# A change to a kernel

A Trainium2 kernel in raw Bass. Each change is traced through the code before it is run; then its result is given, and at the end why.

## The inputs

From the reference program:

~~~python
D_MODEL = 1024
BATCH = 1
SEQ = 256
DEPTH = 2
GRID_W = 64
CTX_LEN = 256
HEAD_DIM = 64
NA_HEADS = 8
NA_WIN_H = 8
NA_WIN_W = 16
GQA_Q_HEADS = 8
GQA_KV_HEADS = 2
GQA_REP = GQA_Q_HEADS // GQA_KV_HEADS
NA_WIDTH = NA_HEADS * HEAD_DIM
GQA_Q_WIDTH = GQA_Q_HEADS * HEAD_DIM
GQA_KV_WIDTH = GQA_KV_HEADS * HEAD_DIM
IN_SIZES = (NA_WIDTH, NA_WIDTH, NA_WIDTH, GQA_Q_WIDTH, GQA_KV_WIDTH, GQA_KV_WIDTH, D_MODEL, D_MODEL)
IN_COLS = sum(IN_SIZES)
IN_SPLITS = tuple(int(v) for v in np.cumsum(IN_SIZES)[:-1])
D_FF = -(-(8 * D_MODEL) // (3 * 256)) * 256
Q_BLOCK = 128
ROPE_THETA = 10000.0
EPS = 1e-6
SCALE = HEAD_DIM ** -0.5
CHUNK = 64
N_HEADS_FOX = 6
N_HEADS_SB = 5
N_HEADS_DSA = 5
W_FOX = N_HEADS_FOX * HEAD_DIM
W_SB = N_HEADS_SB * HEAD_DIM
W_DSA = N_HEADS_DSA * HEAD_DIM
KV_LATENT = 128
N_IDX_HEADS = 4
IDX_DIM = 64
TOPK_MAX = 256
ROPE_THETA_2 = 500000.0
ROPE_DIM = HEAD_DIM // 4
D_FF_2 = 2816
N_BRANCH = 3
_drawn_inputs = setup_inputs
def setup_inputs(seed=0):
    out = dict(first_inputs(seed))
    for name, value in second_inputs(seed + 1).items():
        if name != "x":
            out[name + "_2"] = value
    return out
def setup_inputs(seed=0):
    import zlib
    import numpy as np
    out = dict(_drawn_inputs(seed))
    spreads = {}
    factors = {'norm1': 4.241,
     'na_rpb': 4.119,
     'q_gain': 8.0,
     'k_gain': 7.967,
     'g_ffn1_2': 3.015,
     'g_kv_latent_2': 7.344,
     'g_idx_k_2': 4.015,
     'g_ffn2_2': 4.574,
     'g_final_2': 2.772}
    for name, (base, spread) in spreads.items():
        noise = np.random.default_rng([zlib.crc32(name.encode()), seed]).standard_normal(out[name].shape)
        drawn = base * np.exp(spread * noise) if base else spread * noise
        out[name] = __import__('jax').numpy.asarray(drawn.astype(out[name].dtype))
    for name, factor in factors.items():
        out[name] = (out[name] * factor).astype(out[name].dtype)
    return out
~~~

## The kernel

This version passes the check below. Parts that the changes do not touch are left out, as marked.

~~~python
import itertools
from contextlib import ExitStack
import concourse.bass as bass
import numpy as np
from concourse import mybir
F32 = mybir.dt.float32
F32R = mybir.dt.float32r
ALU = mybir.AluOpType
ACT = mybir.ActivationFunctionType
AX_X = mybir.AxisListType.X
P = 128
S = 256
D = 1024
KC = D // P
DH = 64
DEPTH = 2
# ... lines 17 to 27 left out
RING = 4
SLOT = 2048
# ... lines 30 to 115 left out
        self.slot, self.landed = n % RING, 0
        self.ahead = 0
class Plan:
    def __init__(self):
        self.items, self.pieces, self.splits = [], [], []
        self.full, self.taken, self.lin, self.counts = [0] * 8, [0] * 8, 0, {}
        self.in_slot, self.held = [0] * RING, None
    def add(self, kind, **kw):
        self.items.append(dict(kind=kind, **kw))
        return self.items[-1]
# ... lines 126 to 134 left out
    def piece(self, src, length, split=True):
        p = Piece(len(self.pieces), len(self.splits) if split else None, src, length)
        self.in_slot[p.slot] += 16 * len(p.srcs)
        p.landed = self.in_slot[p.slot]
# ... lines 139 to 143 left out
        self.counts[name] = self.counts.get(name, 0) + n
# ... lines 145 to 155 left out
def hybrid_kernel(nc, xt, vec_d, con_d, tables_d, rpb, w, out):
    with ExitStack() as ctx:
        def sb(name, n, kind=F32):
            return ctx.enter_context(nc.sbuf_tensor(name, [P, n], kind))
        def over(name, n, at, kind=F32R):
# ... lines 161 to 169 left out
        ring = [sb(f"ring{i}", SLOT) for i in range(RING)]
        w_hi = [sb(f"w_hi{i}", SLOT, F32R) for i in range(2)]
# ... lines 172 to 182 left out
        mod = [sb(f"mod{l}", 96) for l in range(DEPTH)]
        amp = [sb(f"amp{l}", 32) for l in range(DEPTH)]
# ... lines 185 to 201 left out
        nav, gv, y1 = arena[:, 7168:9216], arena[:, 9216:9728], arena[:, 9728:13824]
        mod_sum = arena[:, 11264:13312]
# ... lines 204 to 247 left out
        def v(name, at=0, n=1):
# ... lines 249 to 255 left out
        landed = [sem(f"slot{i}_landed") for i in range(RING)]
# ... lines 257 to 259 left out
        mod_acc, mod_sums = sem("mod_products_added"), sem("mod_rows_summed")
        psum_full = [sem(f"psum{i}_full") for i in range(8)]
        psum_taken = [sem(f"psum{i}_taken") for i in range(8)]
        piece_begun, w_hi_ready, w_lo_ready = sem("piece_begun"), sem("w_hi_ready"), sem("w_lo_ready")
        setup, silu_c_ready, amp_ready = sem("setup"), sem("silu_c_ready"), sem("amp_ready")
        x_done, squares, sq_added, rstd_ready = (sem(n) for n in ("x_done", "squares", "squares_added", "rstd_ready"))
# ... lines 266 to 282 left out
        plan = Plan()
        add, fill, linear, piece, count = plan.add, plan.fill, plan.linear, plan.piece, plan.count
# ... lines 285 to 303 left out
        def mod_rows(l, units):
# ... lines 305 to 312 left out
            for j, vecs in units:
                f = fill(MOD_BANK)
                for c in range(KC):
# ... lines 316 to 320 left out
                    if c % 4 == 3:
                        total = dict(j=j, half=half, vecs=vecs, f=f, acc=m["acc"], sums=None if half else count("mod_sums"))
                        to_sum.append(total)
                        for slot in (0, 1) if vecs == 2 else (half,):
                            summed_by[slot] = total
# ... lines 326 to 328 left out
        def mod_loads(l, js, bufs, after=None, src=mod_src):
            for i in range(KC * len(js)):
                k = len(loaded)
                loaded.append(dict(buf=bufs[k % 2], slot=k % 2, landed=16 * (k // 2 + 1)))
                yield add("mod_load", src=src(l, js[i // KC], i % KC), before=own[k - 2] if k > 1 else None,
                          after=after if i < 2 else None, **loaded[k])
        def some(unit, n):
            for _ in range(n):
                next(unit, None)
        def in_turn(unit, loads, n):
            for _ in range(n):
                next(unit, None)
                next(loads, None)
        def amps(l, which):
            add("amp", l=l, which=which, n=count("amp"))
        def sums(T, two=False):
            direct = dict(alone=turns_of[0] % 2, sq=plan.counts["squares"]) if last_alone[0] else {}
            return dict(T=T, two=two, added=plan.counts["sq_added"], f=fill(V_BANK), n=count("norm"), **direct)
        def spread(T, two=False):
            return dict(f2=fill(T_BANKS[0]), g=fill(T_BANKS[1]) if two else None)
        def half_norm(l, which, s, stride=SQ):
            n = dict(l=l, which=which, s=s, stride=stride, f2=fill(T_BANKS[s]), g=None, base=plan.counts["h"], y=plan.counts.get("norm_y", 0),
                     nf=plan.counts.get("norm_full", 0), odd=plan.counts.get("odd_lo", 0), **sums(S))
# ... lines 352 to 362 left out
        def half_chunks(n, a, b):
            for k in range(a, b):
                add("half_chunk", n=n, k=k)
        def by_stream(tiles, terms, g, src, l, which, among):
            def tile(p, c, m, s, **kw):
                return add("resid", pieces=[p], tiles=[(c, linear())], T=S, s=s, how="mod", parts=[[(0, at, k) for at, k in terms(m)]],
                           g=g, xd=[None], halves=None, nxt=[prep(c, S, "stats", s=s)], src=src, **kw)
            last = tiles[-1][0]
            for i, (p, c, m) in enumerate(tiles):
                tile(p, c, m, 0, quiet=i > 0, hold=p is last)
            x = half_norm(l, which, 0)
            add("half_row", n=x)
            for (p, c, m), (mids, first, behind) in zip(tiles, among):
                half_chunks(x, *first)
# ... lines 377 to 383 stand in the diff
            nxt = [add("ahead_hi", p=None)]
            add("half_row", n=y)
            half_chunks(y, 0, 2)
            nxt.append(add("ahead_lo", p=None))
            half_chunks(y, 2, 5)
            return x, y, nxt
        def full_norm(T, l, which, ahead=False):
            n = dict(sums(T), **spread(T))
            n = dict(l=l, which=which, base=plan.counts.get("h", 0), y=plan.counts.get("norm_y", 0),
                     nf=plan.counts.get("norm_full", 0), ahead=ahead, **n)
            if ahead:
                return add("norm_row", **n)
            apply_norm(n)
        def apply_norm(n):
            T = n["T"]
            add("apply" if n["ahead"] else "norm", **{k: x for k, x in n.items() if k != "kind"})
# ... lines 400 to 403 left out
        def prep(c, T, kind, g=None, s=None):
# ... lines 405 to 409 left out
            d = dict(c=c, T=T, kind=kind, g=g, s=s, j=j, wide=wide, alone=alone, sq=count("squares", k), added=count("sq_added", 1 if c and not alone else 0))
# ... lines 411 to 415 left out
        def feat(name, src, chunks, T, length=SLOT, fresh=None, norm=None, l=0):
# ... lines 417 to 419 left out
            for i, c in enumerate(chunks):
                f = both[i] if together else linear()
                feats[name, c] = f
                if norm:
                    norm.update((spread if i else sums)(**norm["of"]))
                add("feat", name=name, p=p, c=c, i=i, n=len(chunks), T=T, f=f, fresh=fresh if i == 0 else None, norm=norm, l=l,
# ... lines 426 to 431 left out
        def tok(name, src, n, length, cols, T, dst, scaled=False, n_out=None):
# ... lines 433 to 435 left out
            add("tok", pieces=ps_, cols=cols, T=T, dst=dst, fs=fs, scaled=scaled, n=n_out or cols)
        def gate_up(src, i, T, fresh=None, norm=None, scaled=False, wide=False):
# ... lines 438 to 448 left out
        def resid(srcs, tiles, T, how, parts, g=None, nxt=None):
# ... lines 450 to 454 left out
            add("resid", pieces=pieces, tiles=tiles, T=T, how=how, parts=parts, g=g, xd=xd, halves=halves, nxt=nxt,
                last=last_prep[0] if wide and tiles[0][0] else None)
# ... lines 457 to 502 left out
        def first_tiles(f):
# ... lines 504 to 520 left out
            def split(j):
# ... lines 522 to 560 left out
        def first_block(l):
            last = l == DEPTH - 1
            T = S if last else SQ
            f = w["w_in"][l]
            if l == 0:
                turned, first = first_tiles(f)
# ... lines 567 to 606 left out
            gates = gate()
            if l == 0:
# ... lines 609 to 657 left out
                add("keys_swap", n=plan.counts["rope"] - 2)
# ... lines 659 to 661 left out
                rope(ropes[3:], 1, need=(hn["last"],))
                att(g)
                next(gates)
# ... lines 665 to 668 left out
                next(gates)
# ... lines 670 to 676 left out
                next(gates)
# ... lines 678 to 680 left out
                for i in range(left):
                    att(g)
                    inner = plan.items[-1]
                    some(gates, tiles_behind(i))
# ... lines 685 to 687 left out
            else:
                next(q[0])
                for a in nxt:
                    a["p"] = plan.items[-1]["p"]
                plan.items[-1].update(mids={18: ("sums", ny), 30: ("spread", ny)}, odd=nx["odd"])
                next(q[0])
# ... lines 694 to 709 left out
                next(vals)
                head_spread(hn, 3, 4)
                tok("nav", w["w_nav"][l], 2, SLOT, 512, SQ, nav)
                next(vals)
                rope(ropes, 1, need=(hn["last"],))
# ... lines 715 to 722 stand in the diff
                pp = piece(w["pab"][l][u], SLOT)
                prods = [[linear() for b in range(2)] for m in range(2)]
                add("merge1", T=T, u=u, l=l, pp=pp, prods=prods, y=plan.counts["y"] - 8, mg=plan.counts.get("mg", 0),
                    sig=count("sig", 4))
                count("mg", 2)
# ... lines 728 to 731 left out
            src = (h_hi, h_lo, SQ, "mg", plan.counts["mg"] - KC)
            for u in range(4 if last else 2):
                resid([(w["wo"][l][u], SLOT)], (2 * u, 2 * u + 1), T, "mod",
                      [[(0, (k * 2 + m) * P, k) for k in range(KC)] for m in range(2)], (l, 16), ("stats", None, 0 if last else None))
                plan.items[-1].update(src=src)
            if last:
                nx = half_norm(l, 1, 0, None)
                add("half_row", n=nx, pe=True)
                half_chunks(nx, 0, KC + 2)
                ffn(w["ffn_in"][l], w["ffn_out"][l], "mod_wide", (l, 40), ("final", fn_amp), fresh=plan.counts["h"], odd=nx["odd"])
                return
            wo = [piece(w["wo"][l][u], SLOT) for u in (2, 3)]
            nx, ny, nxt = by_stream([(wo[m // 2], 4 + m, m % 2) for m in range(4)], lambda m: [((k * 2 + m) * P, k) for k in range(KC)],
                                    (l, 16), src, l, 1,
                                    (([(18, "sums")], (0, 0), ()), ([(0, "spread")], (0, 3), ("ahead_hi", (3, 5), "ahead_lo", (5, 6))),
                                     ((), (6, 6), ((6, 8),)), ((), (8, 9), ((9, KC + 2),))))
            half_chunks(ny, 5, KC + 2)
            for half in range(2):
                for i in range(FT // 2):
                    gate_up(w["ffn_in"][l][half * FT // 2 + i], i, T)
                    if half == i == 0:
# ... lines 753 to 755 left out
                        g.update(streams=(nx, ny), mids={18: ("sums", ny), 30: ("spread", ny)})
                    in_turn(mods, units[1], 1 if i else 0)
                add("hidden", T=T, n=plan.counts["hid"], i=FT // 2 - 1, prev=last_u[0], silu=None)
                down = w["ffn_out"][l]
                for c in range(6 if half else KC):
                    resid([(down[2 * c + half], 11 * P)], (c,), T, "mod", [[(0, k * P, k) for k in range(11)]], (l, 40),
                          ("stats",) if half else None)
                    src = (hid_hi, hid_lo, T, "hid", plan.counts["hid"] - FT // 2)
                    plan.items[-1].update(src=src)
                    in_turn(mods, units[1], 1 if half else 0)
# ... lines 766 to 780 stand in the diff
                      [[(k // 11, (k % 11) * P, k) for k in range(FT)]], g, nxt)
                plan.items[-1].update(src=(hid_hi, hid_lo, S, "hid", plan.counts["hid"] - FT))
        def defer(two=False):
            return dict(of=dict(T=S, two=two))
        def second_block(l):
            ffn(w["ffn1_in"][l], w["ffn1_out"][l], "half", None, ("defer", v("g_mix", 8 * l, 8)), fresh=plan.counts["h"],
                norm=defer(two=l == 0))
# ... lines 788 to 791 left out
            def chunks(i, **kw):
# ... lines 793 to 795 left out
                return feat(f"2f{l}", src, list(pair), S, **kw)
            def fc(c):
                return feats[f"2f{l}", c]
            def index(t):
                add("index", t=t, after=plan.counts["rope"], twice=plan.counts["key_twice"], fs=[fill(T_BANKS[h % 2]) for h in range(4)],
                    n=[count("relu") for _ in range(4)])
            foxes = []
            def fox(*hs):
                for h in hs:
                    foxes.append(fill(T_BANKS[h % 2]))
                    add("fox_bias", h=h, f=foxes[-1], ls=plan.counts["fox_ls"])
# ... lines 807 to 816 left out
            run_all(chunks(0, fresh=plan.counts["h"], norm=defer()), chunks(1))
            add("y2_pad", after=fc(QI + 1))
            tok(f"vb{l}", w["vb2"][l], 2, 4 * 384, 384, S, vb2, scaled=True, n_out=330)
# ... lines 820 to 823 left out
            next(t)
# ... lines 825 to 828 left out
            next(t)
# ... lines 830 to 832 left out
            next(t)
            kv = [fill(b) for b in (T_BANKS[0], T_BANKS[1], V_BANK)]
            add("kvup", l=l, fs=kv, need=hn["last"])
            kv_last[0] = kv[-1]
            rope([(feat2, KX * S, DH), (feat2, QI * S, 0), (feat2, (QI + 1) * S, 0)], 2, need=(hn["last"],))
# ... lines 838 to 926 left out
        items, splits = plan.items, plan.splits
        block = ctx.enter_context(nc.Block())
        @block.sync
        def _(sp):
# ... lines 931 to 933 left out
            sp.dma_start(con[:, 0:CON["spread"][1]], con_d[:, 0:CON["spread"][1]]).then_inc(s_con, 16)
# ... lines 935 to 940 left out
            for p in plan.pieces:
                if p.n == 2:
                    first_mod(1)
                    sp.dma_start(con[:, CON["spread"][1]:], con_d[:, CON["spread"][1]:]).then_inc(s_spread, 16)
                if p.n >= RING:
                    sp.wait_ge(piece_begun, p.n - RING + 2)
                for a, n, src in p.srcs:
# ... lines 948 to 951 left out
                    sp.dma_start(dst, src).then_inc(landed[p.slot], 16)
# ... lines 953 to 958 left out
        def _(pe):
# ... lines 960 to 970 left out
            def run(p, mm):
                if p.n not in begun:
                    begun.add(p.n)
                    mm.then_inc(piece_begun, 1)
            def product(fs, n, groups, fresh=None, need=None, at_col=0, mids={}, more=False, hold=False, odd=None):
# ... lines 976 to 978 left out
                first, at_mm = left[0], 0
# ... lines 980 to 1045 left out
            def pe_sums(n):
# ... lines 1047 to 1050 left out
                if "alone" in n:
                    pe.wait_ge(squares, n["sq"])
# ... lines 1053 to 1106 left out
            def pe_first_part(st):
# ... lines 1108 to 1113 left out
                for wpart, part in (("hi", "hi"), ("lo", "hi"), ("hi", "lo")):
                    if part == "hi":
                        pe.wait_ge(w_hi_ready if wpart == "hi" else w_lo_ready, st["j"] + 1)
# ... lines 1117 to 1127 left out
            def pe_mod(st):
# ... lines 1129 to 1132 left out
                pe.wait_ge(*((landed[p.slot], p.landed) if p else (mod_landed[st["slot"]], st["landed"])))
# ... lines 1134 to 1143 left out
            def pe_mod_sum(st):
# ... lines 1145 to 1147 left out
                pe.wait_ge(mod_acc, st["acc"])
# ... lines 1149 to 1196 left out
            def pe_tok(st):
                T, cols, n = st["T"], st["cols"], len(st["pieces"])
                per = KC // n
                for j, p in enumerate(st["pieces"]):
                    for f in st["fs"] if j == 0 else ():
                        room(f)
                    pe.wait_ge(w_hi_ready, 2 * p.s + 2)
# ... lines 1204 to 1311 left out
            def pe_resid(st):
                hi, lo, stride, ready, base = st["src"]
# ... lines 1314 to 1320 left out
                first = st["tiles"][0][0] == 0
# ... lines 1322 to 1387 left out
            do = dict(first_norm=pe_first_norm, first_mod=pe_first_mod, first_turn=pe_first_turn, first_part=pe_first_part,
                      half_row=pe_half_row, norm=pe_norm, norm_row=pe_norm, end=pe_norm, mod=pe_mod, mod_sum=pe_mod_sum, gv=pe_gv, mod_turn=pe_mod_turn, feat=pe_feat, gate_up=pe_gate_up, tok=pe_tok,
# ... lines 1390 to 1396 left out
        def _(act):
            chain, split = [0], [0]
            def link(ins):
                chain[0] += 1
                ins.then_inc(act_chain, 1)
                act.wait_ge(act_chain, chain[0])
            def full(f):
# ... lines 1404 to 1420 stand in the diff
                           vec[:, VEC["c"]:VEC["c"] + 16].rearrange("p (s c) -> p s c", s=2), ACT.Silu)\
                .then_inc(silu_c_ready, 1)
            act.wait_ge(s_x, 32)
            def act_prep(d):
                c, T = d["c"], d["T"]
                if d["kind"] in ("defer", "final"):
                    act.activation(high_of(d), xs(c, 0), ACT.Copy, scale=d["g"][:, c:c + 1]).then_inc(h_hi_ready, 1)
# ... lines 1428 to 1431 left out
                if s is not None:
                    act.activation(dst[:, s * S:(s + 1) * S], xs(c, s), ACT.Square).then_inc(squares, 1)
                    return
                act.activation(by_s(dst, T), xt_of(c, T), ACT.Square).then_inc(squares, 1)
                if d["kind"] == "final":
                    act.activation(dst[:, S:2 * S], xs(c, 0), ACT.Square, scale=v("final_norm", c)).then_inc(squares, 1)
            def act_first_squares(st):
                for c in range(KC):
                    act.activation(by_s(y1[:, c * SQ:(c + 1) * SQ], SQ), xt_of(c, SQ), ACT.Square).then_inc(squares, 1)
            def act_first_norm(st):
                act_root(st["n"])
            def act_first_split(st):
                p, half = st["p"], st["half"]
                act.wait_ge(landed[p.slot], p.landed)
                a = slice(half * SLOT // 2, (half + 1) * SLOT // 2)
                act.activation(w_hi[p.s][:, a], ring[p.slot][:, a], ACT.Copy).then_inc(w_hi_ready, 1)
                split[0] = 2
            def act_first_rows(st):
                n, c = st["n"], st["c"]
                act.wait_ge(amp_ready, n["amp", c // 4])
# ... lines 1452 to 1455 left out
                for s in range(2):
                    ins = act.activation(at_T(h_hi, c, SQ, s * S, S), y1[:, c * SQ + s * S:c * SQ + (s + 1) * S], ACT.Identity,
                                         scale=amp[0][:, 2 * c + s:2 * c + s + 1], bias=mod[0][:, 2 * c + s:2 * c + s + 1])
                ins.then_inc(h_hi_ready, 1)
            def act_first_out(st):
                c, f = st["c"], st["f"]
                full(f)
                act.activation(at_T(naq, c, SQ), ps[f.bank][:, 0:SQ], ACT.Copy, scale=SCALE).then_inc(psum_taken[f.bank], 1)
            def act_root(n):
                f, nt = n["f"], n["T"] // P
                full(f)
                if not n["two"]:
                    o = n.get("s", 0) * 2
# ... lines 1469 to 1471 left out
                act.activation(sums2[:, 2:4], ps[f.bank][:, 2:4], ACT.Copy)
# ... lines 1473 to 1476 left out
            def act_half_row(st):
                act_root(st["n"])
            def act_half_chunk(st):
                n, c = st["n"], st["k"]
                l, which, s = n["l"], n["which"], n["s"]
                if c < KC:
# ... lines 1483 to 1487 left out
                    act.activation(high_row(n, c), t, ACT.Identity, bias=mod[l][:, b:b + 1]).then_inc(h_hi_ready, 1)
                    if c % 2:
                        act.activation(t, t, ACT.Identity, bias=mod[l][:, b:b + 1]).then_inc(norm_full, 1)
            def act_norm(st):
                act_root(st)
                act_apply(st)
            def act_apply(st):
                T, m, a = st["T"], mod[st["l"]], amp[st["l"]]
                which = st["which"]
                def hi(c):
                    act.wait_ge(norm_full, st["nf"] + (c + 1) * (T // S))
                    act.activation(at_T(h_hi, c, T), normed(st, c)[:, 0:T], ACT.Copy).then_inc(h_hi_ready, 1)
                for c in range(KC):
# ... lines 1501 to 1504 left out
                    if st["ahead"]:
                        act.wait_ge(amp_ready, st["amp"])
# ... lines 1507 to 1513 left out
            def act_feat(st):
                ahead(st["p"])
# ... lines 1516 to 1523 left out
                act.activation(dst, ps[f.bank][:, 0:T], ACT.Copy, scale=SCALE if st["name"] == "naq" else 1.0)\
                    .then_inc(psum_taken[f.bank], 1)
            def act_tok(st):
                for p in st["pieces"]:
                    ahead(p)
                for t, f in enumerate(st["fs"]):
                    full(f)
# ... lines 1531 to 1537 stand in the diff
                full(st["f"])
                act.activation(gv, ps[st["f"].bank][:, 0:SQ], ACT.Copy).then_inc(psum_taken[st["f"].bank], 1)
            def half_copy(f, i):
                full(f)
                act.activation(tmp[i][:, S:SQ], ps[f.bank][:, S:SQ], ACT.Copy).then_inc(half_out, 1)
            def hid_wide(n, i):
                act.wait_ge(hid_in, n)
                act.activation(hid_both[:, i * SQ:i * SQ + S], tmp[2 + i % 2][:, 0:S], ACT.Copy).then_inc(hid_hi_ready, 1)
            def hid_part(u, i, T):
                taken(u)
                act.activation(at_T(hid_hi, i, T), tmp[2 + i % 2][:, 0:T], ACT.Copy).then_inc(hid_hi_ready, 1)
            def act_gate_up(st):
                ahead(st["p"])
# ... lines 1551 to 1574 left out
            def act_resid(st):
                if st["halves"]:
                    ((c, f),), (d,), (n,) = st["tiles"], st["nxt"], st["xd"]
                    for p, e in zip(st["pieces"], (st["last"], None)):
                        ahead(p)
# ... lines 1580 to 1587 left out
                for p in () if st.get("quiet") else st["pieces"]:
                    ahead(p)
# ... lines 1590 to 1605 left out
            def act_keys_swap(st):
                act.wait_ge(rope_ready, st["n"])
                for to, of in ((0, DH), (DH, 0)):
                    act.activation(gk[to:to + DH, SQ:2 * SQ], gk[of:of + DH, 0:SQ], ACT.Copy).then_inc(keys_swapped, 1)
            def act_att(st):
# ... lines 1611 to 1627 left out
                def copy_y(i):
# ... lines 1629 to 1631 left out
                    act.activation(p["y"][0:n, :], ps[f.bank][0:n, 0:S], ACT.Copy).then_inc(psum_taken[f.bank], 1)
# ... lines 1633 to 1638 left out
            def act_y_split(st):
# ... lines 1640 to 1643 left out
                act.activation(hi, y, ACT.Copy).then_inc(y_hi_ready, 1)
            def act_merge1(st):
# ... lines 1646 to 1656 left out
                for m in range(2):
                    act.wait_ge(mg_full, st["mg"] + m + 1)
                    act.activation(at_T(h_hi, 2 * u + m, SQ, 0, T), tmp[2 * m][:, 0:T], ACT.Copy).then_inc(mg_hi_ready, 1)
            def act_merge2(st):
# ... lines 1661 to 1665 left out
                def hi(m, n):
                    act.wait_ge(mg_full, n)
                    act.activation(at_T(mg2_hi, m, S), merged(0, m), ACT.Copy).then_inc(mg_hi_ready, 1)
                if m == 0:
                    open_gates(0)
                ahead(st["p"])
# ... lines 1672 to 1677 left out
            def act_kvup(st):
                for f, dst, n in zip(st["fs"], (kc2, vc2[:, 0:DH], vc2[:, DH:2 * DH]), (S, DH, DH)):
                    full(f)
                    act.activation(dst, ps[f.bank][:, 0:n], ACT.Copy).then_inc(psum_taken[f.bank], 1)
# ... lines 1682 to 1686 left out
            def act_key_twice(st):
                act.wait_ge(rope_ready, st["n"])
                act.activation(feat2[0:DH, KI * S:(KI + 1) * S], feat2[DH:P, KX * S:(KX + 1) * S], ACT.Copy).then_inc(key_twice, 1)
# ... lines 1690 to 1713 left out
            def act_stick_pv(st):
                f, i = st["f"], st["i"]
                full(f)
                rows = P if i < 2 else DH
                act.activation(y2[0:rows, (3 + i) * S:(4 + i) * S], ps[f.bank][0:rows, 0:S], ACT.Copy).then_inc(psum_taken[f.bank], 1)
# ... lines 1719 to 1725 stand in the diff
            for st in items:
                if st["kind"] in do:
                    do[st["kind"]](st)
        @block.gpsimd
        def _(pool):
# ... lines 1731 to 1733 left out
            def add_squares(d):
                if d and d["c"] and not d["alone"]:
# ... lines 1736 to 1739 left out
                    pool.wait_ge(squares, d["sq"])
# ... lines 1741 to 1744 left out
            def pool_half_chunk(st):
                n, c = st["n"], st["k"]
                s = n["s"]
                if c < KC and c % 2:
                    pool.wait_ge(h_hi_ready, n["base"] + c + 1)
                    pool.wait_ge(norm_full, n["nf"] + c // 2 + 1)
                    pool.tensor_tensor(low_row(n, c), tmp[c % 4][:, s * S:(s + 1) * S], plain(high_row(n, c)), ALU.subtract).then_inc(odd_lo_ready, 1)
            def pool_mod_load(st):
# ... lines 1753 to 1755 left out
                if m and m["kind"] == "mod_acc":
                    pool.wait_ge(mod_acc, m["acc"])
# ... lines 1758 to 1761 left out
                pool.dma_start(st["buf"][:, 0:SLOT].rearrange("p (u n) -> p u n", u=st["src"].shape[1]), st["src"]).then_inc(mod_landed[st["slot"]], 16)
# ... lines 1763 to 1822 left out
        def _(dve):
            chain, split = [0], [0]
# ... lines 1825 to 1832 left out
            def ahead(p, keep=0):
                while split[0] < 2 * p.ahead - keep:
                    q, h = splits[split[0] // 2], split[0] % 2
                    split[0] += 1
                    n = q.length // 2
                    c = slice(h * n, (h + 1) * n)
                    dve.wait_ge(w_hi_ready, 2 * q.s + h + 1)
                    dve.tensor_tensor(ring_lo[q.slot][:, c], ring[q.slot][:, c], plain(w_hi[q.s % 2][:, c]), ALU.subtract)\
                        .then_inc(w_lo_ready, 1)
# ... lines 1842 to 1851 left out
            def dve_first_squares(st):
                for c in range(1, KC):
                    dve.wait_ge(squares, c + 1)
# ... lines 1855 to 1867 left out
            def dve_first_turn(st):
                half, f = st["half"], st["f"]
                full(f)
                m = mod[0][:, 0:32].rearrange("p (v h q s) -> p v h q s", v=2, h=2, q=4)[:, :, half]
# ... lines 1872 to 1875 left out
                for s in range(2):
                    ins = dve.scalar_tensor_tensor(amp[0][:, 0:16].rearrange("p (c s) -> p c s", s=2)[:, 4 * half:4 * half + 4, s],
                                                   mod[0][:, 16:32].rearrange("p (c s) -> p c s", s=2)[:, 4 * half:4 * half + 4, s], 1.0,
                                                   v("norm1", 4 * half, 4), ALU.add, ALU.mult)
                ins.then_inc(amp_ready, 1)
            def dve_first_split(st):
                p, half = st["p"], st["half"]
                a = slice(half * SLOT // 2, (half + 1) * SLOT // 2)
                dve.wait_ge(w_hi_ready, st["j"] + 1)
                dve.tensor_tensor(ring_lo[p.slot][:, a], ring[p.slot][:, a], plain(w_hi[p.s][:, a]), ALU.subtract).then_inc(w_lo_ready, 1)
                split[0] = 4
            def dve_first_rows(st):
# ... lines 1888 to 1892 left out
                if c % 4 == 0:
                    dve.wait_ge(amp_ready, n["amp", c // 4])
                dve.wait_ge(h_hi_ready, c + 1)
                for s in range(2):
                    a = y1[:, c * SQ + s * S:c * SQ + (s + 1) * S]
                    dve.tensor_scalar(a, a, amp[0][:, 2 * c + s:2 * c + s + 1], mod[0][:, 2 * c + s:2 * c + s + 1], ALU.mult, ALU.add)\
# ... lines 1899 to 1905 stand in the diff
                    full(f)
                    dve.tensor_copy(row[:, :], ps[f.bank][:, :]).then_inc(psum_taken[f.bank], 1)
            def dve_mod_acc(st):
                c, vecs, b = st["c"], st["vecs"], st["before"]
                if b and b["half"]:
                    full(b["f"])
                elif b:
                    dve.wait_ge(mod_sums, b["sums"])
                dve.wait_ge(mod_landed[st["slot"]], st["landed"])
                n = st["acc"] - 2 * vecs
                for k in range(2):
                    by_k = st["buf"][:, 0:SLOT].rearrange("p (n k m) -> p k n m", n=2, k=2)[:, k]
                    for s in range(vecs):
                        at = (s if vecs == 2 else c // 4) * 1024
                        a = mod_sum[:, at:at + 1024].rearrange("p (n m) -> p n m", n=2)
                        by = silu_c[:, (2 * (c % 4) + k) * 32 + s:(2 * (c % 4) + k) * 32 + s + 1]
                        if k or c % 4:
                            dve.wait_ge(mod_acc, n - vecs + 1)
# ... lines 1924 to 1926 left out
                        ins.then_inc(mod_acc, 1)
                        n += 1
            def dve_mod_sum(st):
# ... lines 1930 to 1933 left out
            def dve_mod_turn(st):
                l, j, f = st["l"], st["j"], st["f"]
                full(f)
                dve.tensor_tensor(mod[l][:, 32 * j:32 * j + 32].rearrange("p (g q s) -> p q g s", g=4, q=4),
# ... lines 1938 to 1941 left out
            def dve_amp(st):
                l, which = st["l"], st["which"]
                a3 = amp[l][:, :].rearrange("p (n s) -> p n s", s=2)
                m3 = mod[l][:, :].rearrange("p (n s) -> p n s", s=2)
# ... lines 1946 to 1950 left out
            def dve_recip(n):
                f, nt = n["f"], n["T"] // P
                taken(f)
                if not n["two"]:
                    o = n.get("s", 0) * 2
# ... lines 1956 to 1970 left out
            def dve_half_row(st):
                dve_recip(st["n"])
            def dve_half_chunk(st):
# ... lines 1974 to 1976 left out
                if c < KC:
# ... lines 1978 to 1981 left out
                    elif c >= 4:
                        dve.wait_ge(h_lo_ready, n["base"] + c - 2)
# ... lines 1984 to 1989 left out
                if c >= 2 and c % 2 == 0:
                    b = mod[n["l"]][:, 48 * n["which"] + 2 * (c - 2) + s:][:, 0:1]
                    dve.wait_ge(h_hi_ready, n["base"] + c - 1)
                    dve.scalar_tensor_tensor(low_row(n, c - 2), tmp[(c - 2) % 4][:, half], b, plain(high_row(n, c - 2)),
                                             ALU.add, ALU.subtract).then_inc(h_lo_ready, 2)
            def dve_norm(st):
# ... lines 1996 to 1998 left out
                def lo(c):
                    dve.wait_ge(h_hi_ready, st["base"] + c + 1)
                    dve.tensor_tensor(at_T(h_lo, c, T), tmp[c % 4][:, 0:T], plain(at_T(h_hi, c, T)), ALU.subtract)\
                        .then_inc(h_lo_ready, 1)
                for c in range(KC):
                    if c >= 4:
                        dve.wait_ge(h_lo_ready, st["base"] + c - 3)
# ... lines 2006 to 2017 left out
            def dve_norm_row(st):
# ... lines 2019 to 2022 left out
            def dve_apply(st):
                for c in range(KC):
                    dve.wait_ge(h_hi_ready, st["base"] + c + 1)
                    dve.tensor_tensor(at_T(h_lo, c, st["T"]), normed(st, c), plain(at_T(h_hi, c, st["T"])), ALU.subtract)\
                        .then_inc(h_lo_ready, 1)
            def dve_feat(st):
# ... lines 2029 to 2042 left out
            def dve_tok(st):
                for p in st["pieces"]:
                    ahead(p)
# ... lines 2046 to 2058 left out
            def dve_gate_up(st):
                T, i, a, u = st["T"], st["i"], st["a"], st["u"]
                if st["wide"]:
                    ahead(st["p"], 0 if st["norm"] else 1)
# ... lines 2063 to 2070 left out
                    ahead(st["p"])
# ... lines 2072 to 2077 left out
                ahead(st["p"])
# ... lines 2079 to 2087 left out
                dve.tensor_tensor(tmp[2 + i % 2][:, 0:T], t, ps[u.bank][:, 0:T], ALU.mult).then_inc(psum_taken[u.bank], 1)
            def dve_hidden(st):
                if st["silu"]:
                    hid_rest_wide(st["n"], st["i"])
                else:
                    hid_rest(st["n"], st["i"], st["T"])
# ... lines 2094 to 2100 stand in the diff
                def low(d):
                    if "h" in d:
                        c = d["c"]
                        dve.wait_ge(h_hi_ready, d["h"])
                        dve.scalar_tensor_tensor(low_of(d), xs(c, 0), d["g"][:, c:c + 1], plain(high_of(d)), ALU.mult, ALU.subtract)\
                            .then_inc(h_lo_ready, 1)
                if st["halves"]:
                    ((c, f),), (d,) = st["tiles"], st["nxt"]
                    t = tmp[c % 4][:, 0:S]
                    for p, e in zip(st["pieces"], (st["last"], None)):
                        ahead(p)
# ... lines 2112 to 2117 left out
                    else:
                        l, g = st["g"]
                        by = mod[l][:, 2 * (g + c):2 * (g + c) + 1]
# ... lines 2121 to 2124 left out
                for p in () if st.get("quiet") else st["pieces"]:
                    ahead(p)
                T = st["T"]
                for c, f in st["tiles"]:
# ... lines 2129 to 2131 left out
                    else:
                        l, g = st["g"]
                        for s in range(T // S) if st.get("s") is None else (st["s"],):
                            o, a = 2 * (g + c) + s, s * S if st.get("s") is None else 0
                            ins = dve.scalar_tensor_tensor(xs(c, s), ps[f.bank][:, a:a + S], mod[l][:, o:o + 1], xs(c, s),
# ... lines 2137 to 2324 left out
                dve.tensor_tensor(z, z, ps[f.bank][:, 0:384], ALU.subtract).then_inc(psum_taken[f.bank], 1)
            def dve_end(st):
                dve_recip(st)
                f = st["f2"]
                full(f)
                for c in range(KC):
# ... lines 2331 to 2337 stand in the diff
                      index_round=dve_index_round, index_end=dve_index_end, stick_z=dve_stick_z, stick_ln=dve_stick_ln,
                      stick_acc=dve_stick_acc, end=dve_end)
            for st in items:
                if st["kind"] in do:
                    do[st["kind"]](st)
def layout(inputs):
# ... lines 2344 to 2350 left out
    def gate_up(m):
# ... lines 2352 to 2365 left out
    parts2 = ("q_a", "k_a", "v_a", "f", "q_b", "k_b", "v_b", "q_c", "ckv", "q_i", "k_i", "w_i", "gates")
    def second_in(m):
        c = {n: m[:, at2[i]:at2[i + 1]] for i, n in enumerate(parts2)}
        feat = pairs(np.concatenate([c["q_a"], c["k_a"], pad(c["q_b"], 1, 384), pad(c["k_b"], 1, 384),
                                     pad(c["q_c"], 1, 384), c["ckv"], c["q_i"], c["gates"]], 1))
# ... lines 2371 to 2373 left out
        return feat, kidx, va, vb
# ... lines 2375 to 2386 left out
    weights = {
        "mod": [a["w_mod"][l].reshape(2, 4, P, 12, 512).transpose(3, 0, 2, 1, 4).reshape(24, P, SLOT) for l in L],
# ... lines 2389 to 2393 left out
        "ffn_in": [gate_up(a["w_ffn_in"][l]) for l in L],
# ... lines 2395 to 2437 left out
~~~

## The check

Each version is built for the chip and then run in the instruction-level simulator with its race detector on. The run must end, and the outputs must be finite and agree with the reference within bounds. A version can fail by a data race, a semaphore race, a deadlock, NaN or inf, wrong values, a read of memory that it has not written, or a refusal by the build. The simulator fills memory that was never written with NaN and refuses most reads of bytes that still belong to an earlier tile. The race detector takes semaphore waits and drains, with what follows from them, as order. Queue order serves between TensorE's matmuls and transposes, except in the row-tile case below; on another engine it does not order a compute instruction's write after an earlier compute instruction's read, whatever the distance. It also counts as data races, when nothing orders them, two engines on one PSUM bank and 32-partition quadrant, reads included; two matmuls from different row tiles of one tiling mode into one bank and quadrant; and two Pool instructions in which different Q7 cores both read or both write the same 16 partitions, the cores being counted from each operand's start partition. A wait on an engine's compute instruction covers its earlier compute instructions. Most reads of SBUF or PSUM bytes last written under another tensor's name are refused, padding included.

## Change 1, to the kernel above

~~~diff
--- before.py
+++ after.py
@@ -377,7 +377,7 @@
                 tile(p, c, m, 1, quiet=True, mids={at: (what, x) for at, what in mids})
                 for what in behind:
                     if isinstance(what, str):
-                        add(what, p=last)
+                        add(what, p=last, keep=1 if what[:5] == "first" else 0)
                     else:
                         half_chunks(x, *what)
             y = half_norm(l, which, 1)
@@ -715,8 +715,10 @@
                 add("keys_swap", n=plan.counts["rope"] - 4)
                 g = attention([na_pair(i, 0, 0, SQ) for i in range(4)] + [gq_pair(i, 0, 0, SQ) for i in range(4)])
             while g["i"] < len(g["steps"]) + 4:
+                at = g["i"]
                 att(g)
-                next(gates, None)
+                if at not in (1, 16):
+                    next(gates, None)
             run_all(gates)
             amps(l, 1)
             for u in range(4):
@@ -766,15 +768,16 @@
             out2 = [piece(down[2 * c + 1], 11 * P) for c in (6, 7)]
             amps(1, 0)
             units[1, 1] = by_stream([(out2[m], 6 + m, m) for m in range(2)], lambda m: [(k * P, k) for k in range(11)], (l, 40), src, 1, 0,
-                                    (([(14, "sums"), (30, "spread")], (0, 0), ((0, 2), "ahead_hi", (2, 5), "ahead_lo", (5, 7))),
+                                    (([(14, "sums"), (30, "spread")], (0, 0), ((0, 2), "first_hi", (2, 4), "ahead_hi", "first_lo", (4, 5), "ahead_lo", (5, 7))),
                                      ((), (7, 8), ((8, KC + 2),))))
         def ffn(w_in, w_out, how, g, nxt, fresh=None, norm=None, odd=None):
+            base, squares = plan.counts["h"], plan.counts["squares"]
             for i in range(FT):
                 gate_up(w_in[i], i, S, fresh=fresh if i == 0 else None, norm=norm if i == 0 else None, scaled=how == "half", wide=True)
                 if i == 0:
                     plan.items[-1]["odd"] = odd
-                if i == 0 and norm and norm["of"].get("two"):
-                    add("x_scaled", base=plan.counts["h"], squares=plan.counts["squares"])
+                if 2 <= i < 6 and norm and norm["of"].get("two"):
+                    add("x_scaled", base=base, squares=squares, cs=range(2 * i - 4, 2 * i - 2))
             add("hidden", T=S, n=plan.counts["hid"], i=FT - 1, prev=last_u[0], silu=plan.counts["silu"])
             for c in range(KC):
                 resid([(w_out[2 * c + k], 11 * P) for k in range(2)], (c,), S, how,
@@ -1404,17 +1407,17 @@
                 act.wait_ge(psum_full[f.bank], f.full)
             def taken(f):
                 act.wait_ge(psum_taken[f.bank], f.taken)
-            def ahead(p):
-                while split[0] < p.ahead:
-                    q = splits[split[0]]
+            def ahead(p, keep=0):
+                while split[0] < 2 * p.ahead - keep:
+                    q, h = splits[split[0] // 2], split[0] % 2
                     split[0] += 1
-                    act.wait_ge(landed[q.slot], q.landed)
-                    if q.s >= 2:
-                        act.wait_ge(piece_begun, splits[q.s - 2].n + 2)
+                    if h == 0:
+                        act.wait_ge(landed[q.slot], q.landed)
+                        if q.s >= 2:
+                            act.wait_ge(piece_begun, splits[q.s - 2].n + 2)
                     n = q.length // 2
-                    for h in range(2):
-                        act.activation(w_hi[q.s % 2][:, h * n:(h + 1) * n], ring[q.slot][:, h * n:(h + 1) * n], ACT.Copy)\
-                            .then_inc(w_hi_ready, 1)
+                    act.activation(w_hi[q.s % 2][:, h * n:(h + 1) * n], ring[q.slot][:, h * n:(h + 1) * n], ACT.Copy)\
+                        .then_inc(w_hi_ready, 1)
             act.wait_ge(s_vec, 16)
             act.wait_ge(setup, 4)
             act.activation(silu_c[:, :].rearrange("p (c s) -> p s c", s=32)[:, 0:2, :],
@@ -1531,7 +1534,7 @@
                     act.activation(st["dst"][:, t * st["cols"]:t * st["cols"] + st["n"]], ps[f.bank][:, 0:st["n"]], ACT.Copy,
                                    scale=rstd[:, t:t + 1] if st["scaled"] else 1.0).then_inc(psum_taken[f.bank], 1)
             def act_ahead(st):
-                ahead(st["p"])
+                ahead(st["p"], st.get("keep", 0))
             def act_norm_row(st):
                 act_root(st)
             def act_gv(st):
@@ -1719,7 +1722,7 @@
             def act_end(st):
                 act_root(st)
             do = dict(first_squares=act_first_squares, first_norm=act_first_norm, first_split=act_first_split, first_rows=act_first_rows, first_out=act_first_out,
-                      half_row=act_half_row, half_chunk=act_half_chunk, norm=act_norm, norm_row=act_norm_row, apply=act_apply, gv=act_gv, ahead=act_ahead, ahead_hi=act_ahead, feat=act_feat, tok=act_tok, gate_up=act_gate_up,
+                      half_row=act_half_row, half_chunk=act_half_chunk, norm=act_norm, norm_row=act_norm_row, apply=act_apply, gv=act_gv, ahead=act_ahead, ahead_hi=act_ahead, first_hi=act_ahead, feat=act_feat, tok=act_tok, gate_up=act_gate_up,
                       hidden=act_hidden, resid=act_resid, head_squares=act_head_squares, head_sums=act_head_sums, keys_swap=act_keys_swap, att=act_att,
                       y_split=act_y_split, merge1=act_merge1, merge2=act_merge2, kvup=act_kvup, fox_ls=act_fox_ls, key_twice=act_key_twice, index=act_index,
                       stick_z=act_stick_z, stick_ln=act_stick_ln, stick_acc=act_stick_acc, stick_pv=act_stick_pv, end=act_end)
@@ -1899,7 +1902,7 @@
                         .then_inc(first_lo_in, 1)
                 low(c)
             def dve_ahead(st):
-                ahead(st["p"])
+                ahead(st["p"], st.get("keep", 0))
             def dve_mod(st):
                 if st["c"] == KC - 1:
                     f = st["f"]
@@ -2094,7 +2097,7 @@
             def dve_x_scaled(st):
                 dve.wait_ge(h_hi_ready, st["base"])
                 dve.wait_ge(squares, st["squares"])
-                for c in range(KC):
+                for c in st["cs"]:
                     ins = dve.scalar_tensor_tensor(xs(c, 0), xs(c, 0), v("final_norm", c), row[:, S:2 * S], ALU.mult, ALU.mult)
                 link(ins)
             def dve_resid(st):
@@ -2331,7 +2334,7 @@
                     dve.scalar_tensor_tensor(arena[:, c * S:(c + 1) * S], xs(c, 0), v("g_final", c), ps[f.bank][:, 0:S],
                                              ALU.mult, ALU.mult).then_inc(out_ready, 1)
             do = dict(first_squares=dve_first_squares, first_norm=dve_first_norm, first_scaled=dve_first_scaled, first_row=dve_first_row, first_turn=dve_first_turn, first_split=dve_first_split, first_rows=dve_first_rows,
-                      mod=dve_mod, mod_acc=dve_mod_acc, mod_sum=dve_mod_sum, mod_turn=dve_mod_turn, amp=dve_amp, half_row=dve_half_row, half_chunk=dve_half_chunk, norm=dve_norm, norm_row=dve_norm_row, apply=dve_apply, ahead=dve_ahead, ahead_lo=dve_ahead, feat=dve_feat, tok=dve_tok, gate_up=dve_gate_up,
+                      mod=dve_mod, mod_acc=dve_mod_acc, mod_sum=dve_mod_sum, mod_turn=dve_mod_turn, amp=dve_amp, half_row=dve_half_row, half_chunk=dve_half_chunk, norm=dve_norm, norm_row=dve_norm_row, apply=dve_apply, ahead=dve_ahead, ahead_lo=dve_ahead, first_lo=dve_ahead, feat=dve_feat, tok=dve_tok, gate_up=dve_gate_up,
                       hidden=dve_hidden, x_scaled=dve_x_scaled, resid=dve_resid, head_sums=dve_head_sums,
                       head_spread=dve_head_spread, rope=dve_rope, att=dve_att, y_split=dve_y_split, merge1=dve_merge1,
                       merge2=dve_merge2, y2_pad=dve_y2_pad, fox_ls=dve_fox_ls, fox_bias=dve_fox_bias, index=dve_index, index_caps=dve_index_caps,
~~~

### Trace

1. The hunks in order.
 - `by_stream`: string entries now carry `keep`, which is 1 for names starting with "first" and 0 otherwise.
 - Attention loop: `next(gates, None)` is skipped at step indices 1 and 16.
 - `units[1, 1]`: the list for the first tile gains `"first_hi"` and `"first_lo"`, and its half chunks are regrouped.
 - `ffn`: `x_scaled` becomes four items at i = 2..5, each with `cs`. `base` and `squares` are read at entry.
 - ACT `ahead`: `split[0]` now counts halves, up to `2 * p.ahead - keep`. It touches `ring`, `w_hi`, `landed`, `piece_begun` and `w_hi_ready`.
 - `act_ahead`, `dve_ahead`: pass `keep`.
 - ACT and DVE `do` tables: `first_hi` and `first_lo` are added.
 - `dve_x_scaled`: loops over `st["cs"]`.

2. `by_stream` and `units[1, 1]`. The half-chunk ranges become (0,2), (2,4), (4,5), (5,7), which together still cover 0 to 6 once each. The next tile continues at 7, as before. With `keep=1`, `first_hi` stops one half short of `p.ahead`, and the later `ahead_hi` with `keep=0` does that half. On DVE, `first_lo` also stops one half short, and `ahead_lo` finishes. ACT's item order is `first_hi`, chunks, `ahead_hi`. DVE's `first_lo` comes after `ahead_hi`, so DVE waits for halves that ACT issued earlier. No cycle shows here.

3. The strings from the other caller, in `first_block`, are only "ahead_hi" and "ahead_lo", so keep is 0 there. Both table entries are functions that take `st`. Legal.

4. Skipped gates. Could a gate tile be lost? `run_all(gates)` follows the loop and drains the generator. Could the later `merge1` write of `h_hi` overtake a delayed gate matmul that reads it? ACT writes `h_hi` after `mg_full`, which follows the products of that merge. TensorE issued those after the gates, and the Trainium skill's TensorE page states that matmuls complete in program order. The body of `gate` is left out, so its own buffers cannot be checked.

5. `x_scaled`. Trips: i = 2 gives chunks 0 and 1, i = 3 gives 2 and 3, i = 4 gives 4 and 5, i = 5 gives 6 and 7. FT is 22 (2816 / 128), so all four exist, and all eight chunks are scaled once before the residual tiles. `base` equals the `fresh` argument for that call, which is evaluated just before entry, so the wait is on a count already produced. `link(ins)` after each pair makes DVE wait on its own chain, so later reads of `xs` are ordered. The local name `squares` shadows the semaphore only inside `ffn`, which waits on nothing itself. `row[:, S:2 * S]` has to survive to i = 5. The printed DVE lines show no write of it between those trips, though parts of `dve_gate_up` are left out.

6. ACT `ahead` now counts halves. Every other place that touches ACT's `split` has to use the same unit. It starts as `chain, split = [0], [0]`, which suits both units. It is set in one more place, `act_first_split`:
 `act.activation(w_hi[p.s][:, a], ring[p.slot][:, a], ACT.Copy).then_inc(w_hi_ready, 1)` followed by `split[0] = 2`.
 That function is printed in full and lies outside every hunk.

7. What did 2 mean? In the old `ahead` the counter was `while split[0] < p.ahead` with `q = splits[split[0]]`, one unit per piece. So 2 meant that pieces s = 0 and s = 1 were done by `first_split`. DVE's counterpart, `dve_first_split`, sets `split[0] = 4`, and DVE's `ahead` uses `splits[split[0] // 2]`, which is halves: 4 halves, the same two pieces. Under the new ACT loop, 2 means that only piece s = 0 is done.

8. First ACT `ahead` after the start, with `2 * p.ahead` above 2. State: `first_split` has run four halves, so `w_hi_ready` reaches 4.
 - split = 2: q = splits[1], h = 0. It waits `landed[q.slot] >= q.landed`, already met. `q.s >= 2` is false, so there is no `piece_begun` wait. It copies half 0 of `ring[q.slot]` into `w_hi[1]` again, and `w_hi_ready` becomes 5.
 - split = 3: h = 1, half 1 again, and `w_hi_ready` becomes 6.
 - split = 4: q = splits[2], h = 0. It waits landed and `piece_begun >= splits[0].n + 2`, then writes `w_hi[0]` half 0, and the count becomes 7.
 - split = 5: half 1, and the count becomes 8.
 From here `w_hi_ready` is always two above what the consumers assume.

9. Could the redone copies be harmless because the same bytes are rewritten? The rewrite of `w_hi[1]` has no wait for the TensorE or DVE reads of that buffer. If ACT had meanwhile waited on a PSUM fill that follows those reads, this access alone could be ordered; the deciding lines of `first_part` and `first_tiles` are partly left out. The source needs a look too: with RING = 4 the queue refills that slot once `piece_begun` permits, and this read has only an old `landed` value; whether the refill can come before the read is not traced here. So the rewrite itself may or may not collide.

10. The count lead does not depend on that. For piece s = 2, DVE waits `w_hi_ready >= 2 * q.s + h + 1`, which is 5 for half 0 and 6 for half 1. The redone copies of piece 1 supply both values. DVE then reads `plain(w_hi[0][...])` for `ring_lo` while ACT's copy into `w_hi[0]` brings the count only to 7 and 8. Nothing orders that write before the read. TensorE's wait on `w_hi_ready` for s = 2 asks for 6, also met by the redone piece 1, so its matmul may read the old `w_hi[0]`. DVE also subtracts from `ring[q.slot]` with no `landed` wait in that printed loop. It relied on ACT's wait through the count, so the DMA into that slot loses its order too.

11. Does it repeat? Every later piece s has the same lead of 2: its requirement 2s + 2 is already reached when piece s - 1 is done. The mismatch is never absorbed, since no later line resets ACT's `split`. Could it hang instead? Counts run ahead and all waits are `wait_ge`, so the surplus starves no one. Increments come from ACT alone and in order, so there is no mix of incrementing engines on the semaphore.

12. Weighing. Hunks 1 to 4 and the `x_scaled` split show no fault on the printed lines. The unconverted `split[0] = 2` is certain: it redoes piece 1, and from piece 2 on DVE and TensorE are released one whole piece early, with unordered reads of `w_hi` against ACT's writes. Wrong products would follow too, but the race detector should meet the unordered pair first. Forecast: a data race on `w_hi` (or the ring slot) early in the first block.

Verdict before the run: it fails with a data race (chance of passing: 4 in 100).

### Result

The version read memory that it had not written, or went out of bounds.

~~~text
RuntimeError: Attempt to read data for sbuf tensor ring1 (id: 10) accessed memory that's potentially conflicting with
  - ring_lo1_50 (line 161, 
~~~

## Trying a fix

Steps 6 to 9 found it: `act_first_split` leaves `split[0] = 2`, now two halves. The message fits step 8's redone copy of `splits[1]`: a read of `ring1` (id 10) meets bytes last written as `ring_lo1_50`, likely the low half placed over that slot. ACT must start at 4, as DVE does.

~~~diff
--- before.py
+++ after.py
@@ -1449,5 +1449,5 @@
                 a = slice(half * SLOT // 2, (half + 1) * SLOT // 2)
                 act.activation(w_hi[p.s][:, a], ring[p.slot][:, a], ACT.Copy).then_inc(w_hi_ready, 1)
-                split[0] = 2
+                split[0] = 4
             def act_first_rows(st):
                 n, c = st["n"], st["c"]
~~~

With 4, ACT's first `ahead` begins at `splits[2]`, half 0, so no half is copied twice and `w_hi_ready` again reads 2 * s + h + 1 after each half. The remaining risk is what the early stop hid: the delayed gates, whose body is left out, the four `x_scaled` items reading `row` and `xs` later, and the order of `first_lo` against the half chunks. None shows a fault on printed lines. Chance of passing: 85 in 100.

The patched version passed the check.

The run confirms that starting ACT's `split` at 4 removes the refused read, and the whole change then passes the check; the patched version was not run on a chip. The patch cures the fault and gives up nothing: half counting, `keep`, the skipped gates and the four `x_scaled` items all stay. That the low half lies over the slot was a guess at left-out lines, marked likely. No other place to mend shows on the printed lines.

## Why change 1 failed

The deciding rule is the stated check: most reads of bytes last written under another tensor's name are refused, as this one was. Before the change `split[0] = 2` was right, because the loop stepped by whole pieces and used `splits[split[0]]`, so ACT's `ahead` never read piece 1 again after its split.

A chip would likely be harmed too (not run). The reread would put residuals into `w_hi[1]` if the low half is stored over the slot. The early release of step 10 needs no such overlay: engines are unsynchronized and need explicit waits, and a count met by redone work orders nothing of piece 2.

The trace in hindsight. Steps 6 to 8 reached the cause, and the counts in steps 8 and 10 hold. Step 9 went wrong: it asked whether the redone copies are "harmless because the same bytes are rewritten" and looked for a change of source only in a queue refill. It never asked who else writes the source. `ring_lo[p.slot]` is indexed by ring slot, while `w_hi` has two buffers, and the helper `over(name, n, at, kind=F32R)` suggests by its name that it places tensors over others. Its body and the allocation of `ring_lo` are not printed, but the message sets the bytes of `ring1` against `ring_lo1_50`, so a split made in place is a strong reading.

Step 12 then ranked the unordered `w_hi` access first. The reread of piece 1 comes before any copy of piece 2 in ACT's queue, so the illegal source read was the earlier candidate. The early release of step 10 was a real second effect of the same line, which no run showed. The patched version does not have it, since its ACT loop starts at piece 2 and the surplus of two increments is gone.

To carry over. When a loop's progress counter changes unit, convert every place that sets or reads it, and run the first trip from that value. If the trip repeats work, check whether its source has since been overwritten, under its own name or another's, and which waits its extra increments meet too early.
